# A change to a kernel

A Trainium2 kernel in raw Bass. Each change is traced through the code before it is run; then its result is given, and at the end why.

## The inputs

From the reference program:

~~~python
D_MODEL = 2048
BATCH = 1
SEQ = 256
DEPTH = 2
CHUNK = 64
EPS = 1e-6
D_MIX = D_MODEL
D_LRU = D_MIX // 2
LRU_BLOCKS = 16
LRU_BLOCK = D_LRU // LRU_BLOCKS
CONV_WIDTH = 4
LRU_C = 8.0
HEAD_DIM = 64
N_Q_HEADS = (D_MIX - D_LRU) // HEAD_DIM
N_KV_HEADS = 2
Q_PER_KV = N_Q_HEADS // N_KV_HEADS
Q_DIM = N_Q_HEADS * HEAD_DIM
KV_DIM = N_KV_HEADS * HEAD_DIM
IN_COLS = 2 * D_LRU + Q_DIM + 2 * KV_DIM
WINDOW = 128
WINDOW_CHUNKS = WINDOW // CHUNK
S5_GROUP = 16
S5_GROUPS = D_MODEL // S5_GROUP
S5_STATE = 64
D_FF = 4 * D_MODEL
N_EVEN = (DEPTH + 1) // 2
N_ODD = DEPTH // 2
NEG_INF = -1e30
kernel_name = "hybrid_rglru_swa_sink_s5_trunk"
~~~

The reference program's inputs, by name, type and shape:

~~~text
x: float32 [1, 256, 2048]
mix_norm_e: float32 [1, 2048]
w_in_e: float32 [1, 2048, 3328]
conv_w: float32 [1, 4, 1024]
conv_b: float32 [1, 1024]
lru_wa: float32 [1, 16, 64, 64]
lru_ba: float32 [1, 1024]
lru_wx: float32 [1, 16, 64, 64]
lru_bx: float32 [1, 1024]
lru_lambda: float32 [1, 1024]
q_gain: float32 [1, 64]
k_gain: float32 [1, 64]
sinks: float32 [1, 16]
w_out_e: float32 [1, 2048, 2048]
mix_norm_o: float32 [1, 2048]
s5_lam_re: float32 [1, 128, 64]
s5_lam_im: float32 [1, 128, 64]
s5_log_step: float32 [1, 128]
s5_b_re: float32 [1, 128, 64, 16]
s5_b_im: float32 [1, 128, 64, 16]
s5_c_re: float32 [1, 128, 16, 64]
s5_c_im: float32 [1, 128, 16, 64]
s5_d: float32 [1, 2048]
w_glu: float32 [1, 2048, 4096]
ffn_norm: float32 [2, 2048]
w_up: float32 [2, 2048, 8192]
w_down: float32 [2, 8192, 2048]
~~~

## The kernel

This version passes the check below. Parts that the changes do not touch are left out, as marked.

~~~python
from contextlib import ExitStack, contextmanager
import math
import concourse.bass as bass
from concourse import mybir
F32 = mybir.dt.float32
F32R = mybir.dt.float32r
ACT = mybir.ActivationFunctionType
ALU = mybir.AluOpType
AX = mybir.AxisListType
P = 128
D = 2048
L = 256
# ... lines 13 to 23 left out
FF = 4 * D
QTR = FF // D
UK = 4
NU = KC // UK
TW = 2 * P
NT = 64
TPC = 4
SH = 16
CT = 4
NC4 = L // CT
NSLOT = 6
S_IN, S_OUT, S_DIR, S_COS, S_SIN, S_ALL = 0, 512, 1024, 1280, 1536, 2048
# ... lines 36 to 42 left out
V_ALONE = 13
# ... lines 44 to 50 left out
P_GLU = P_MLP0 + 16 * QTR
# ... lines 52 to 61 left out
    def __init__(self, sem, value=0):
        self.sem, self.start, self.count, self.seen = sem, value, 0, 0
# ... lines 64 to 72 left out
    def wait(self, eng, n=1):
# ... lines 74 to 78 left out
def trips(eng, n, *per_trip):
    entry = [t.value for t, _ in per_trip]
    seen = [t.seen for t, _ in per_trip]
    with eng.Fori(0, n) as i:
        for (t, k), at in zip(per_trip, entry):
            t.start, t.count = at + i * k, 0
        yield i
        for (t, k), was in zip(per_trip, seen):
            assert t.seen - was == k, (t.sem, t.seen - was, k)
    for (t, k), at, was in zip(per_trip, entry, seen):
        t.start, t.count, t.seen = at + n * k, 0, was + n * k
def trunk_kernel(nc, x, mix_norm_e, w_in_e, conv_w, conv_b, lru_wa, lru_ba, lru_wx, lru_bx, lru_lambda,
# ... lines 91 to 94 left out
    with ctx:
        def sb(name, shape, dt=F32, on=ctx):
            return on.enter_context(nc.sbuf_tensor(name, shape, dt))
        def sem(name):
            return ctx.enter_context(nc.semaphore(name))
# ... lines 100 to 102 left out
        xT = sb("xT", [P, KC, L])
# ... lines 104 to 118 left out
        with ExitStack() as o:
            xin = sb("xin", [P, 2, D], on=o)
# ... lines 121 to 171 left out
        ident = sb("ident", [P, P])
# ... lines 173 to 186 left out
        ps = ctx.enter_context(nc.psum_tensor("ps", [P, 4, 512], F32))
        px = ctx.enter_context(nc.psum_tensor("px", [P, 4, 512], F32))
# ... lines 189 to 215 left out
        pair_read = sem("pair_read")
        hid_ready = sem("hid_ready")
        op_hi = sem("op_hi")
        a1_ready = sem("a1_ready")
# ... lines 220 to 224 left out
        rms_var = sem("rms_var")
# ... lines 226 to 260 left out
        expd = sem("expd")
        probs = sem("probs")
        p_t = sem("p_t")
        p_copied = sem("p_copied")
        att_o = sem("att_o")
        d_zero = sem("d_zero")
        d_loaded = sem("d_loaded")
        ct_mm = sem("ct_mm")
        ct_ready = sem("ct_ready")
        bp_ready = sem("bp_ready")
        cti_ident = sem("cti_ident")
        win_ready = sem("win_ready")
        kd1_ready = sem("kd1_ready")
        k_mm = sem("k_mm")
        kx_ready = sem("kx_ready")
        wout_ready = sem("wout_ready")
        uc_ready = sem("uc_ready")
        pp_zero = sem("pp_zero")
        last_squares = sem("last_squares")
        half_done = sem("half_done")
        half_crossed = sem("half_crossed")
# ... lines 282 to 288 stand in the diff
        s5_rot = sem("s5_rot")
        s5_z = sem("s5_z")
        s5_rho = sem("s5_rho")
        s5_g = sem("s5_g")
        s5_p = sem("s5_p")
        s5_sum = sem("s5_sum")
        s5_y = sem("s5_y")
        s5_ge = sem("s5_ge")
        s5_hi = sem("s5_hi")
        zeroed = sem("zeroed")
        block = ctx.enter_context(nc.Block())
        braw = bc[:, 0].rearrange("p k (j h) -> p k j h", h=SH)
        craw = bc[:, 1].rearrange("p k (c n) -> p k c n", c=KC)
        kshift = bc.rearrange("p w k (c n) -> p (w k) c n", c=KC)
        kdir = stg.rearrange("p b (c n) -> p (b c) n", n=TPC * HD)
        identg = ident.rearrange("p (t g h) -> p g t h", t=TPC, g=2)
        W = [s5w[:, k, :] for k in range(20)]
        step, a, hb, tmp, s2, c2, ac, ea, th = W[:9]
        lre, lim = lcol[:, 0, :], lcol[:, 1, :]
        em1, mask, t1, t2_, sinb, cosb, X, Y = W[9:17]
        cr, ci, n2 = coef[:, 0, :], coef[:, 1, :], W[19]
        S = [ls[:, k, :] for k in range(6)]
        def steps_of(c):
            return slice(TPC * c, TPC * c + TPC)
        def win_bank():
            return px[:, 0:2, 0:4 * (HD + SH)].rearrange("p b (t n) -> p b t n", t=2)
        def ct_bank():
            return px[:, 2, 0:2 * HD].rearrange("p (k n) -> p k n", k=2)
        def ct_of(c, k):
            return cti[:, c % 2, :, k * (HD + SH):k * (HD + SH) + SH]
        def v_bank(c):
            bank = ps[:, 1] if c % 2 and c < V_ALONE else px[:, 0]
            return bank.rearrange("p (t k n) -> p t k n", t=TPC, k=2)
        def y_bank():
            return px[:, 2, 0:L].rearrange("p (t n) -> p t n", t=TPC)
        def rho_bank():
            return px[:, 1, :].rearrange("p (t k n) -> p t k n", t=TPC, k=2)
        def g_bank():
            return px[:, 3, :].rearrange("p (t k n) -> p t k n", t=TPC, k=2)
# ... lines 328 to 334 left out
            return slot_of(c)[:, S_COS:S_SIN].rearrange("p (t n) -> p t n", t=TPC).unsqueeze(2)\
                .to_broadcast([P, TPC, 2, NC4])
        def sin_of(c):
            return slot_of(c)[:, S_SIN:S_ALL].rearrange("p (t k n) -> p t k n", t=TPC, k=2)
        root18 = pb[0:NH, 0].rearrange("p n q -> p (n q)")[:, 0:L]
        def out_unit(u):
            return (u // 2, 2 + u % 2) if u < 8 else (u % 4, (u - 8) // 4)
        def out_banks(p):
            b = 2 * ((P_OUT + p) % 2)
            return ps[:, b:b + 2, :] if p < 2 else px[:, 2 * (p - 2):2 * (p - 2) + 2, :]
        def squares_of(j, c):
            return pt[:, j % 2].rearrange("p n q -> p (n q)")[:, c * L:c * L + L]
        def wide_root(half):
            return px[:, half // 2, (half % 2) * L:(half % 2) * L + L]
        def operands_behind(j):
            return ((0, 1), (2, 3), (4, 5, 6), (7,))[j]
        def inputs_beside(c):
            return {0: (6,), 1: (7, 8), 2: (9,), 3: (10, 11), 4: (12,), 5: (13, 14), 6: (15,)}.get(c, ())
        def sum_bank(n):
            return px[:, 0 if n == 3 else 3, 0:L]
        def prepared_at(c):
            return 4 + 41 * c // 15
        def wide(t, s):
            return t[:, s].rearrange("p (k a) n -> p k (a n)", k=2)
        def turned_x(b, h):
            return px[:, 2 * (b % 2) + h, :]
        def block_banks(g0, b):
            return 2 * ((g0 + b) % 2)
        def gain(col):
            return pcol[:, bass.ds(col, 1)]
        def double_pairs(eng, n_pairs, body, *per_pair, first=0, last=0):
            for j in range(first):
                body(j, j % 2)
            mid = (n_pairs - first - last) // 2
            if mid:
                with trips(eng, mid, *per_pair) as i:
                    body(i * 2 + first, 0)
                    body(i * 2 + (first + 1), 1)
            for j in range(n_pairs - last, n_pairs):
                body(j, j % 2)
        @block.sync
        def _(sp):
            def load_pair(g, wide, row0, col0, turn=0):
                for s in range(NU):
                    if not (isinstance(g, int) and g == 0):
                        sp.wait_ge(lo_split, (g - 1) * NU + (s + 1))
                    src = wide[bass.ds(row0 + (s + turn) % NU * UK * P, UK * P), bass.ds(col0, TW)]
                    sp.dma_start(raw[:, s], src.rearrange("(c p) n -> p c n", p=P)).then_inc(landed[s], 16)
            def load_block(g, src, row0, col0):
                for u in range(2 * NU):
                    sp.wait_ge(lo_split, (g - 1) * NU + (u + 1))
                    rows = src[bass.ds(row0 + u * 2 * P, 2 * P), bass.ds(col0, 512)]
                    sp.dma_start(wide(raw, u % NU), rows.rearrange("(c p) n -> p c n", p=P)).then_inc(landed[u % NU], 16)
            def load_mlp(g0, layer, quarters=QTR, blocks=False):
                with sp.Fori(0, quarters) as q:
                    with sp.Fori(0, 8) as j:
                        load_pair(q * 16 + j + g0, w_up[layer], 0, q * D + j * TW)
                    if blocks:
                        with sp.Fori(0, 4) as b:
                            load_block(q * 16 + b * 2 + (g0 + 8), w_down[layer], q * D, b * 512)
                    else:
                        with sp.Fori(0, 8) as j:
                            load_pair(q * 16 + j + (g0 + 8), w_down[layer], q * D, j * TW)
            def load_x(b):
                sp.dma_start(xin[:, :, bass.ts(b, 512)], x[0].rearrange("(a p) d -> p a d", p=P)[:, :, bass.ts(b, 512)])\
# ... lines 400 to 418 left out
            for k, w in enumerate((lru_wa, lru_wx)):
                for h in range(2):
                    half = slice(64 * h, 64 * h + 64)
# ... lines 422 to 433 left out
            load_mlp(P_MLP0, 0, QTR - 1)
            g = P_MLP0 + 16 * (QTR - 1)
            with sp.Fori(0, 8) as j:
                load_pair(j + g, w_up[0], 0, j * TW + (QTR - 1) * D)
            for j in range(2):
                load_pair(g + 8 + j, w_down[0], (QTR - 1) * D, j * TW)
# ... lines 440 to 449 left out
            for j in range(2, 8):
                load_pair(g + 8 + j, w_down[0], (QTR - 1) * D, j * TW)
# ... lines 452 to 494 left out
            g = P_MLP1 + 16 * (QTR - 1) + 8
            for b in range(3):
                sp.wait_ge(pair_read, g + 2 * (b + 1))
                sp.dma_start(frames[:, :, bass.ts(b, 512)], xin[:, :, bass.ts(b, 512)]).then_inc(out_stored, 16)
            for h in range(2):
                sp.wait_ge(pair_read, g + 7 + h)
                sp.dma_start(frames[:, h, bass.ts(3, 512)], xin[:, h, bass.ts(3, 512)]).then_inc(out_stored, 16)
            sp.wait_ge(out_stored, 16 * 5)
        @block.tensor
        def _(pe):
            mm = nc.tensor.matmul
            pe.wait_ge(consts, 1)
            pe.wait_ge(gain_loaded, 16)
            nc.tensor.transpose(px[:, 3, 0:KC], prow[0:KC, :], ident[0:KC, 0:KC]).then_inc(gain_t, 1)
            def channels_major(i):
                pe.wait_ge(x_loaded[i // 2], 16)
                if i >= 3:
                    pe.wait_ge(x_copied, i - 2)
                    pe.wait_ge(a1_ready, i - 2)
                for c in range(2):
                    for a in range(2):
                        last = nc.tensor.transpose(px[:, i % 3, c * L + a * P:c * L + a * P + P],
                                                   xin[:, a, bass.ts(2 * i + c, P)], ident[:, :])
                last.then_inc(xt_done, 1)
            def first_unit(u):
                s, h = divmod(u, 2)
                pe.wait_ge(lo_split, u + 1)
                pe.wait_ge(a1_ready, 2 * (s + 1))
                for t in range(2):
                    for c in range(UK):
                        k = s * UK + c
                        cols = slice(t * P, t * P + P)
                        mm(ps[:, 2 * h + t, :], Wh[:, u % NU, c, cols], A1[:, k, :], start=(k == 0), stop=False)
# ... lines 528 to 534 stand in the diff
                        k = 2 * u + c
                        high = A2[:, k, h * P:h * P + P]
                        low = A2[:, k, L + h * P:L + h * P + P]
                        to = ps[:, d + h, :]
                        mm(to, high, wide(Wh, u % NU)[:, c], start=(k == 0), stop=False)
                        mm(to, high, wide(Wl, u % NU)[:, c], start=False, stop=False)
                        last = mm(to, low, wide(Wh, u % NU)[:, c], start=False, stop=(k == KC - 1))
                    return last
# ... lines 543 to 550 stand in the diff
                if by_halves:
                    last.then_inc(half_done, 1)
                    for u in range(NU, 2 * NU):
                        products(u, 1).then_inc(unit_done, 1)
            def pair(g, d, A, ready=None, base=0, per_unit=0, turn=0, beside=None, freed=None):
                b = 2 * d
                if freed is not None:
                    pe.wait_ge(pair_read, freed)
                elif not (isinstance(g, int) and g < 2):
                    pe.wait_ge(pair_read, g - 1)
                for s in range(NU):
                    pe.wait_ge(lo_split, g * NU + (s + 1))
                    if ready is not None:
                        pe.wait_ge(ready, base + per_unit * (s + 1))
                    for t in range(2):
                        for c in range(UK):
                            n = s * UK + c
                            k = (n + turn * UK) % KC
                            cols = slice(t * P, t * P + P)
                            mm(ps[:, b + t, :], Wh[:, s, c, cols], A[:, k, :], start=(n == 0), stop=False)
                            last = mm(ps[:, b + t, 0:L], Wl[:, s, c, cols], A[:, k, 0:L], start=False, stop=(n == KC - 1))
# ... lines 572 to 574 left out
            def halved_pair(g, d, A):
                pe.wait_ge(pair_read, g - 1)
                for t, s in ((0, 0), (0, 1), (0, 2), (1, 0), (1, 1), (0, 3), (1, 2), (1, 3)):
                    if t == 0:
                        pe.wait_ge(lo_split, g * NU + (s + 1))
                    for c in range(UK):
                        k = s * UK + c
                        cols = slice(t * P, t * P + P)
                        mm(ps[:, 2 * d + t, :], Wh[:, s, c, cols], A[:, k, :], start=(k == 0), stop=False)
                        last = mm(ps[:, 2 * d + t, 0:L], Wl[:, s, c, cols], A[:, k, 0:L],
# ... lines 585 to 593 left out
            def parameters():
                pe.wait_ge(gain_ready, 1)
                pe.wait_ge(par_loaded, 16 * N_PAR)
                row = px[:, 3]
                nc.tensor.transpose(row[:, 0:N_PCOL], prow[:, :], ident[0:N_PCOL, 0:N_PCOL])
                nc.tensor.transpose(row[:, 120:120 + N_PCOL2], prow2[:, :], ident[0:N_PCOL2, 0:N_PCOL2])
                nc.tensor.transpose(row[:, 146:146 + P], lrow[:, :], ident[:, :])
# ... lines 601 to 623 left out
            for a in range(2):
                last = mm(sum_bank(1)[:, bass.ts(a, P)], ones[:, :], sq[:, a, 0:P], start=True, stop=True)
            last.then_inc(rms_sum, 1)
            def head_sums(j):
                pe.wait_ge(qk_sq, j + 1)
                for c in range(2 if j < 4 else 1):
                    i = 2 * j + c
                    last = mm(px[0:NH, 3, L:2 * L], hsel[:, 16 - 2 * i:16 - 2 * i + NH], squares_of(j, c),
# ... lines 632 to 639 left out
            def values():
                for w in range(3):
                    last = nc.tensor.transpose(px[:, 2, w * P:w * P + P], kvT[:, 1, w * CH:w * CH + P], ident[:, :])
                last.then_inc(v_t, 1)
            def widen(i, half):
                return mm(px[:, half // 2, (half % 2) * L:(half % 2) * L + L],
                          rsel[:, 2 * i:2 * i + 2, :].rearrange("p h n -> p (h n)"), root_parts[:, :],
                          start=True, stop=True)
            def scores(i):
# ... lines 649 to 653 left out
                for n in range(NCH):
                    for h in range(2):
                        half = slice(64 * h, 64 * h + 64)
                        k0 = max(n - 1, 0) * CH
                        nk = P if n else CH
                        last = mm(px[half, i % 2, n * P:n * P + nk], qT[half, i, n * CH:n * CH + CH],
                                  kd[half, i // 4, k0:k0 + nk], start=True, stop=True)
                last.then_inc(scored, 1)
            def transpose_probs(i):
# ... lines 663 to 665 left out
                for n in range(NCH):
                    nk = P if n else CH
                    last = nc.tensor.transpose(px[0:nk, 2, n * P:n * P + P], pb[:, i % 2, n, 0:nk], ident[:, :])
                last.then_inc(p_t, 1)
            def weigh_values(i):
# ... lines 671 to 673 left out
                for n in range(NCH):
                    for h in range(2):
                        nk = P if n else CH
                        last = mm(px[64 * h:64 * h + 64, 3, n * CH:n * CH + CH],
# ... lines 678 to 680 left out
            def gates(c):
# ... lines 682 to 687 left out
                for k in range(2):
                    last = mm(px[:, c % 2, k * L:k * L + L], wax[:, k, c, :], xc[:, c, :], start=True, stop=True)
# ... lines 690 to 716 left out
            for u in range(4 * NU):
                p, s = out_unit(u)
                if u == 0:
                    pe.wait_ge(pair_read, P_OUT - 1)
                if u == 2:
                    pe.wait_ge(pair_read, P_OUT)
# ... lines 723 to 728 left out
                for t in range(2):
                    for c in range(UK):
                        k = s * UK + c
                        cols = slice(t * P, t * P + P)
# ... lines 733 to 736 left out
            for j in range(4):
                pair(P_OUT + 4 + j, (P_OUT + j) % 2, A2, freed=P_OUT + 1 + j if j < 2 else None)
# ... lines 739 to 747 left out
            def s5_rows_and_kernels(c):
# ... lines 749 to 755 left out
                for t in range(TPC):
                    for k in range(2):
                        for g in range(2):
                            own = slice(64 * g, 64 * g + 64)
# ... lines 760 to 772 left out
            def mlp(g0, a1_at, a1_unit, a2_at, norm, hook):
                def up(j, d, q=0, quarter0=True):
                    pair(q * 16 + j + g0, (g0 + d) % 2, A1, a1_ready, a1_at, a1_unit)
                    if quarter0 and isinstance(j, int) and j == 0:
                        channel_sum(norm)
                def down(j, d, q=0):
                    pair(q * 16 + j + (g0 + 8), (g0 + d) % 2, A2, a2_ready, q * 8 + a2_at, 2)
                for q in range(QTR - 1):
# ... lines 781 to 786 left out
                for j in range(8):
                    up(j, j % 2, QTR - 1, False)
                for j in range(7):
                    down(j, j % 2, QTR - 1)
                halved_pair((QTR - 1) * 16 + 7 + (g0 + 8), (g0 + 7) % 2, A2)
            mlp(P_MLP0, 8, 2, 16, 2, prepare)
            def s5_in(c):
                pe.wait_ge(us_ready, c + 1)
                pe.wait_ge(rows_loaded[c % NSLOT], 16 * (c // NSLOT + 1))
                if c == 1:
                    pe.wait_ge(pair_read, P_GLU)
# ... lines 798 to 801 left out
                for t in range(TPC):
                    for k in range(2):
                        for g in range(2):
                            own = slice(64 * g, 64 * g + 64)
# ... lines 806 to 809 left out
            def s5_out(c):
# ... lines 811 to 814 left out
                for t in range(TPC):
                    for g in range(2):
                        own = slice(64 * g, 64 * g + 64)
                        mm(y_bank()[own, t, :], direct[own, t], us[own, c, t, :], start=True, stop=False)
                    for k in range(2):
                        for g in range(2):
                            own = slice(64 * g, 64 * g + 64)
# ... lines 822 to 825 left out
            def position_sum(squares, first, last):
                for j in range(CT):
                    done = mm(sum_bank(3)[:, 0:NC4], comb[:, (CT - j) % CT:(CT - j) % CT + P], squares[:, j::CT],
                              start=first and j == 0, stop=last and j == CT - 1)
# ... lines 830 to 837 left out
            pe.wait_ge(rms_var, 3)
            def glu_piece(n):
                u, t = divmod(n, 2)
                s, d = glu_unit(u)
                if n == 0:
                    pe.wait_ge(pair_read, P_GLU)
# ... lines 844 to 848 left out
                for c in range(UK):
                    k = s * UK + c
                    cols = slice(t * P, t * P + P)
                    mm(ps[:, 2 * d + t, :], Wh[:, u % NU, c, cols], A2[:, k, :], start=(k == 0), stop=False)
                    last = mm(ps[:, 2 * d + t, 0:L], Wl[:, u % NU, c, cols], A2[:, k, 0:L],
                              start=False, stop=(k == KC - 1))
                if t == 1:
                    last.then_inc(unit_done, 1)
            s5_in(0)
            s5_in(1)
            for c in range(1, KC):
                if c + 1 < KC:
                    s5_in(c + 1)
                if c >= 2:
                    s5_out(c - 2)
                if c >= 10:
                    glu_piece(c - 10)
            s5_out(KC - 2)
            glu_piece(6)
            s5_out(KC - 1)
            for n in range(7, 4 * NU):
                glu_piece(n)
# ... lines 871 to 894 stand in the diff
            fn = nc.scalar.activation
            act.dma_start(prow[0:KC, :], mix_norm_e[0].rearrange("(c p) -> c p", p=P)).then_inc(gain_loaded, 16)
            hi = Tally(op_hi)
            xf = Tally(x_final)
            hid = Tally(hid_ready)
            var = Tally(rms_var)
            root = Tally(rms_root)
            gate = Tally(gated)
            act.preload_act_table(ACT.Copy)
            def split(g, s):
                act.wait_ge(landed[s], (g + 1) * 16)
                if not (isinstance(g, int) and g == 0):
                    act.wait_ge(unit_done, (g - 1) * NU + (s + 1))
                fn(Wh[:, s], raw[:, s], ACT.Copy).then_inc(hi_split, 1)
            def cross_terms(d, banks=None):
                banks = ps[:, 2 * d:2 * d + 2, :] if banks is None else banks
                fn(cross[:, d], banks[:, :, L:2 * L], ACT.Copy).then_inc(crossed, 1)
            def pair(g, d, nxt=True, before=None, beside=None, late=0):
                if nxt:
                    for s in range(NU - late):
# ... lines 915 to 917 left out
                if before:
                    before()
# ... lines 920 to 927 left out
            def operand_from_x(j, col):
                xf.wait(act)
                for c in range(2):
                    last = fn(A1[:, bass.ds(j * 2 + c, 1), 0:L], xT[:, bass.ds(j * 2 + c, 1), :], ACT.Copy,
                              scale=gain(j * 2 + (col + c)))
                hi.inc(last)
            act.wait_ge(gain_ready, 1)
            for i in range(KC // 2):
                act.wait_ge(xt_done, i + 1)
                src = px[:, i % 3, :].rearrange("p (c t) -> p c t", c=2)
                fn(xT[:, 2 * i:2 * i + 2, :], src, ACT.Copy).then_inc(x_copied, 1)
                for c in range(2):
                    last = fn(A1[:, 2 * i + c, 0:L], src[:, c], ACT.Copy, scale=gain(G_MIX0 + 2 * i + c))
                hi.inc(last)
# ... lines 942 to 944 left out
            for a in range(2):
                if a:
                    act.wait_ge(x_squares, a)
                fn(la.rearrange("p c t -> p (c t)"), xin[:, a, :], ACT.Square, accum_out=xsq[:, a:a + 1]).then_inc(x_squares, 1)
# ... lines 949 to 968 left out
            def softmax_exp(i):
# ... lines 970 to 973 left out
                for n in range(NCH):
                    nk = P if n else CH
                    fn(pb[:, d, n, 0:nk], px[:, d, n * P:n * P + nk], ACT.Exp, bias=am[:, d, 1, n:n + 1],
                       scale=HD ** -0.5, accum_out=am[:, d, 2, n:n + 1])
                fn(am[:, d, 3, :], am[:, d, 1, :], ACT.Exp, bias=scol[:, NT + i:NT + i + 1]).then_inc(expd, 1)
            def copy_probs(i):
                d = i % 2
                act.wait_ge(p_t, i + 1)
                fn(pt[0:64, d, 0, :], px[0:64, 2, 0:P], ACT.Copy)
                fn(pt[:, d, 1:NCH, :], px[:, 2, P:NCH * P].rearrange("p (n q) -> p n q", n=NCH - 1), ACT.Copy)\
                    .then_inc(p_copied, 1)
            def attended(i):
# ... lines 986 to 988 left out
                hi.inc(fn(A2[:, LC + i, 0:L], px[:, 3, 0:L], ACT.Copy))
# ... lines 990 to 992 left out
            def gates(c):
                act.wait_ge(gates_mm, c + 1)
                fn(lr[:, c], px[:, c % 2, 0:L], ACT.Sigmoid, bias=pcol2[:, C_BA + c:C_BA + c + 1])
                fn(li[:, c], px[:, c % 2, L:2 * L], ACT.Sigmoid, bias=pcol2[:, C_BX + c:C_BX + c + 1])\
                    .then_inc(gates_sg, 1)
            def beside(n):
# ... lines 999 to 1001 left out
                if n == SLOT_Q:
                    act.wait_ge(kd_ready, 1)
                    fn(kd[64:P, 0, :], kvT[0:64, 0, :], ACT.Copy).then_inc(kd_moved, 1)
                    fn(kd[0:64, 1, :], kvT[64:P, 0, :], ACT.Copy).then_inc(kd_moved, 1)
# ... lines 1006 to 1030 left out
            def lru_high(h):
                act.wait_ge(lru_u, LC)
                for c in range(4 * h, 4 * h + 4):
                    act.wait_ge(lru_y, c + 1)
                    hi.inc(fn(A2[:, c, 0:L], gT[:, c], ACT.Copy))
# ... lines 1036 to 1057 left out
            for j in range(4):
                pair(P_OUT + 4 + j, (P_OUT + j) % 2, before=lambda: act.wait_ge(x_final, j + 3))
                for i in operands_behind(j):
                    operand_from_x(i, G_FF0)
            def half_cross_terms(d, n):
                act.wait_ge(half_done, n)
                fn(cross[:, d, 0], ps[:, 2 * d, L:2 * L], ACT.Copy).then_inc(half_crossed, 1)
            def rest_cross_terms(g, d):
                act.wait_ge(unit_done, (g + 1) * NU)
                fn(cross[:, d, 1], ps[:, 2 * d + 1, L:2 * L], ACT.Copy).then_inc(crossed, 1)
            def mlp(g0, hook, last_hook):
                def up(j, d, q=0, quarter0=True, beside=None):
                    pair(q * 16 + j + g0, (g0 + d) % 2, beside=beside,
                         before=rms if quarter0 and isinstance(j, int) and j == 0 else None)
                    hid.wait(act)
                    c = (g0 + d) % 2
                    hi.inc(fn(A2[:, bass.ds(j * 2, 2), 0:L], cross[:, c], ACT.Copy))
                def down(j, d, q=0, nxt=True, beside=None, late=0):
                    pair(q * 16 + j + (g0 + 8), (g0 + d) % 2, nxt=nxt, beside=beside, late=late)
                for q in range(QTR - 1):
# ... lines 1078 to 1081 left out
                double_pairs(act, 8, lambda j, d: up(j, d, QTR - 1, False), (hi, 2), (hid, 2))
                xf.skip(8 * (QTR - 1))
                for j in range(7):
                    down(j, j % 2, QTR - 1, beside=lambda s: last_hook(j, s))
                g, d = (QTR - 1) * 16 + 7 + (g0 + 8), (g0 + 7) % 2
# ... lines 1087 to 1093 left out
            def s5_c_columns(c):
# ... lines 1095 to 1098 left out
                for k, sign in enumerate((1.0, -1.0)):
                    last = fn(ct_of(c, k), ct_bank()[:, k].rearrange("p (t h) -> p t h", t=TPC), ACT.Copy, scale=sign)
                last.then_inc(ct_ready, 1)
            def s5_b_rows(c):
# ... lines 1103 to 1105 left out
                fn(stg[:, c % 2, S_IN:S_OUT].rearrange("p (b t n) -> p b t n", b=2, t=2),
                   win_bank()[:, :, :, SH:SH + 2 * HD], ACT.Copy).then_inc(win_ready, 1)
# ... lines 1108 to 1113 left out
            def scaled_input(j, s):
                if j >= 1 and s == 2:
# ... lines 1116 to 1121 left out
                    for k in range(2):
                        last = fn(uc[:, b, k], xT[:, 2 * i + k, :].rearrange("p (n j) -> p j n", j=CT), ACT.Copy,
# ... lines 1124 to 1129 left out
            def s5_decay(c):
                if c == 0:
                    fn(rho_bank()[:, :, :, 0], ones[:, 0:2 * TPC].rearrange("p (t k) -> p t k", t=TPC), ACT.Copy, scale=0.0)
                else:
                    act.wait_ge(s5_g, c)
                fn(rho_bank()[:, :, :, 1:NC4],
                   rho4[:, steps_of(c)].unsqueeze(2).unsqueeze(3).to_broadcast([P, TPC, 2, NC4 - 1]), ACT.Copy)\
# ... lines 1137 to 1142 left out
            def s5_high(c):
                act.wait_ge(y_loaded[c % 4], 16 * (c // 4 + 1))
                fn(A2[:, c, 0:L], yt[:, c % 4, :], ACT.Copy).then_inc(s5_hi, 1)
# ... lines 1146 to 1165 left out
            def glu_gate(j, c):
                act.wait_ge(pair_read, j + (P_GLU + 1))
                gate.inc(fn(cross[:, c], cross[:, c], ACT.Sigmoid))
                xf.wait(act)
                for k in range(2):
                    last = fn(A1[:, bass.ds(j + (k - 1), 1), 0:L], xT[:, bass.ds(j + (k - 1), 1), :], ACT.Copy,
                              scale=gain(j + (G_FF1 + k - 1)))
                hi.inc(last)
            def glu(j, d):
                c = (P_GLU + d) % 2
                pair(j + P_GLU, c)
                if d == 1:
                    glu_gate(j, c)
            split(P_GLU + 2, 0)
            split(P_GLU + 2, 1)
            act.wait_ge(unit_done, (P_GLU + 2) * NU - 1)
            cross_terms(P_GLU % 2)
            split(P_GLU + 2, 2)
            act.wait_ge(unit_done, (P_GLU + 2) * NU)
            cross_terms((P_GLU + 1) % 2)
            split(P_GLU + 2, 3)
            glu_gate(1, (P_GLU + 1) % 2)
            with trips(act, 7, (hi, 1), (xf, 1), (gate, 1)) as i:
                glu(i * 2 + 2, 0)
                glu(i * 2 + 3, 1)
            def token_mlp(g0):
                def up(j, d, q=0):
                    pair(q * 16 + j + g0, (g0 + d) % 2,
                         before=rms if isinstance(q, int) and q == 0 and isinstance(j, int) and j == 0 else None)
# ... lines 1195 to 1209 stand in the diff
                    double_pairs(act, 8, lambda j, d: up(j, d, q + 1), (hi, 2), (hid, 2))
                    downs(q + 1)
                double_pairs(act, 8, lambda j, d: up(j, d, QTR - 1), (hi, 2), (hid, 2))
                downs(QTR - 1, 7)
            token_mlp(P_MLP1)
        @block.vector
        def _(dve):
            tt, ts, stt = nc.vector.tensor_tensor, nc.vector.tensor_scalar, nc.vector.scalar_tensor_tensor
            seq = Tally(dve_seq)
            hi = Tally(op_hi)
            sums = Tally(rms_sum)
            root = Tally(rms_root)
            gate = Tally(gated)
            def link(ins):
                seq.inc(ins)
                seq.again(dve)
            def split(g, s):
                dve.wait_ge(hi_split, g * NU + (s + 1))
                tt(Wl[:, s], raw[:, s], Wh[:, s].bitcast(F32), ALU.subtract).then_inc(lo_split, 1)
            def parameters():
                dve.wait_ge(par_t, 1)
                row = px[:, 3]
# ... lines 1232 to 1236 left out
                link(nc.vector.tensor_reduce(idm[:, :], ident.rearrange("p (g h j) -> p j h g", g=2, j=CT)[:, CT - 1], AX.X,
# ... lines 1238 to 1241 left out
            nc.vector.tensor_copy(pcol[:, 0:KC], px[:, 3, 0:KC]).then_inc(gain_ready, 1)
            dve.wait_ge(gain_ready, 1)
            for i in range(KC // 2):
                hi.wait(dve)
                dve.wait_ge(x_copied, i + 1)
                src = px[:, i % 3, :].rearrange("p (c t) -> p c t", c=2)
# ... lines 1248 to 1251 left out
                last.then_inc(a1_ready, 1)
# ... lines 1253 to 1264 left out
            def rms():
                sums.wait(dve)
                ts(nv[:, :], sum_bank(sums.value), 1.0 / D, EPS, ALU.mult, ALU.add).then_inc(rms_var, 1)
# ... lines 1268 to 1270 left out
            def pair(g, d, nxt=True, before=None, beside=None, dest=None, late=0, after=None):
# ... lines 1272 to 1276 left out
                if before:
                    before()
                evict(g, d, dest, after=after)
            def evict(g, d, dest=None, banks=None, after=None):
                dve.wait_ge(crossed, g + 1 if after is None else after)
                banks = ps[:, 2 * d:2 * d + 2, :] if banks is None else banks
                tt(cross[:, d] if dest is None else dest, banks[:, :, 0:L], cross[:, d], ALU.add).then_inc(pair_read, 1)
                dve.wait_ge(pair_read, g + 1)
# ... lines 1285 to 1287 left out
            def residual(j, d):
                xs = xT[:, bass.ds(j * 2, 2), :]
                tt(xs, xs, cross[:, d], ALU.add).then_inc(x_final, 1)
            def operand_from_x(j, col):
                hi.wait(dve)
                for c in range(2):
                    k = bass.ds(j + c, 1)
                    last = stt(A1[:, k, L:2 * L], xT[:, k, :], gain(j + (col + c)), A1[:, k, 0:L].bitcast(F32),
                               ALU.mult, ALU.subtract)
                last.then_inc(a1_ready, 1)
# ... lines 1298 to 1337 left out
            for half in range(2):
                ts(sq[:, half, 0:P], ident[:, :], xsq[:, half:half + 1], None, ALU.mult).then_inc(squared, 4)
# ... lines 1340 to 1356 left out
            def softmax_max(i):
                d = i % 2
                dve.wait_ge(scored, i + 1)
                s = px[:, d, :].rearrange("p (n k) -> p n k", n=NCH)
# ... lines 1361 to 1372 left out
            def attended(i):
                hi.wait(dve)
                tt(A2[:, LC + i, L:2 * L], px[:, 3, 0:L], A2[:, LC + i, 0:L].bitcast(F32), ALU.subtract)\
# ... lines 1376 to 1378 left out
            def beside(n):
                if n == SLOT_SUM:
                    dve.wait_ge(qk_sum, 5)
                    ts(nv[0:NH, :], px[0:NH, 3, L:2 * L], 1.0 / HD, EPS, ALU.mult, ALU.add).then_inc(qk_var, 1)
                    dve.wait_ge(v_t, 1)
                    nc.vector.tensor_copy(vw[:, :, :], px[:, 2, 0:3 * P].rearrange("p (w n) -> p w n", w=3))\
# ... lines 1385 to 1429 left out
            def decay_gain(h):
                c = slice(4 * h, 4 * h + 4)
                dve.wait_ge(lru_sq, h + 1)
                stt(lt[:, c], la[:, c], 1.0, lt[:, c], ALU.add, ALU.mult).then_inc(lru_m2, 1)
            def lru_input(h):
                c = slice(4 * h, 4 * h + 4)
# ... lines 1436 to 1446 left out
            def lru_low(h):
                for c in range(4 * h, 4 * h + 4):
                    hi.wait(dve)
# ... lines 1450 to 1481 left out
            def up(g0, j, d, q=0, quarter0=True, beside=None, after=None):
                c = (g0 + d) % 2
                pair(q * 16 + j + g0, c, beside=beside, after=after,
                     before=rms if quarter0 and isinstance(j, int) and j == 0 else None)
                link(tt(cross[:, c], cross[:, c], rs2, ALU.mult))
                stt(cross[:, c], cross[:, c], 0.0, cross[:, c], ALU.max, ALU.mult).then_inc(hid_ready, 1)
                hi.wait(dve)
                k = bass.ds(j * 2, 2)
                tt(A2[:, k, L:2 * L], cross[:, c], A2[:, k, 0:L].bitcast(F32), ALU.subtract).then_inc(a2_ready, 1)
            def mlp(g0, hook):
                def down(j, d, q=0, beside=None):
                    c = (g0 + d) % 2
                    pair(q * 16 + j + (g0 + 8), c, beside=beside)
                    residual(j, c)
                def halved_down(j, d):
                    c = (g0 + d) % 2
                    g = (QTR - 1) * 16 + j + (g0 + 8)
                    split(g + 1, 0)
                    split(g + 1, 1)
                    for h in range(2):
                        xs = xT[:, 2 * j + h, :]
                        dve.wait_ge(crossed if h else half_crossed, g + 1 if h else 1)
                        tt(cross[:, c, h], ps[:, 2 * c + h, 0:L], cross[:, c, h], ALU.add).then_inc(pair_read if h else half_read, 1)
                        dve.wait_ge(pair_read if h else half_read, g + 1 if h else 1)
                        tt(xs, xs, cross[:, c, h], ALU.add).then_inc(x_final if h else half_final, 1)
                        dve.wait_ge(x_final if h else half_final, 8 * QTR + 8 if h else 1)
                        tt(cross[:, c, h], xs, xs, ALU.mult).then_inc(last_squares, 1)
                for q in range(QTR - 1):
                    for j in range(8):
                        up(g0, j, j % 2, q, q == 0, beside=lambda s: hook(q * 16 + j, s))
                    for j in range(8):
                        down(j, j % 2, q, beside=lambda s: hook(q * 16 + 8 + j, s))
                double_pairs(dve, 8, lambda j, d: up(g0, j, d, QTR - 1, False), (hi, 2), (seq, 2))
                double_pairs(dve, 8, lambda j, d: halved_down(j, d) if isinstance(j, int) and j == 7 else down(j, d, QTR - 1),
                             last=2)
            def token_mlp(g0):
# ... lines 1518 to 1546 stand in the diff
                        dve.wait_ge(win_ready, c + 1)
                        dve.wait_ge(kd1_ready, c + 1)
                        to = kx[:, c].rearrange("p (b t h) -> p b t h", b=2, t=2)
                        diagonal = kd1[:, c % 2].rearrange("p (b t) h -> p b t h", b=2)
                        link(tt(to, win_bank()[:, :, :, 0:SH], diagonal, ALU.add))
                        tt(to, win_bank()[:, :, :, SH + 2 * HD:2 * SH + 2 * HD], to, ALU.add).then_inc(kx_ready, 1)
            mlp(P_MLP0, prepare)
            sums.wait(dve)
            ts(nv[:, 0:NC4], sum_bank(3)[:, 0:NC4], 1.0 / D, EPS, ALU.mult, ALU.add).then_inc(rms_var, 1)
            root.wait(dve)
            inv_root(nv[:, 0:NC4], rss[:, :], nw[:, 0:NC4], done=rss_ready)
            split(P_GLU, 2)
            split(P_GLU, 3)
            def s5_rotate(c):
                dve.wait_ge(s5_v, c + 1)
                dve.wait_ge(rest_loaded[c % NSLOT], 16 * (c // NSLOT + 1))
                if c >= 2:
                    dve.wait_ge(s5_z, c - 1)
                tt(ab[:, c % 2, 0], v_bank(c), cos_of(c), ALU.mult)
                tt(ab[:, c % 2, 1], v_bank(c), sin_of(c), ALU.mult).then_inc(s5_rot, 1)
            def s5_scan(c):
# ... lines 1568 to 1571 left out
                nc.vector.tensor_tensor_scan(px[:, 3, :], px[:, 1, :], zb[:, c % 2].rearrange("p t k n -> p (t k n)"),
# ... lines 1573 to 1586 left out
            def glu_gate(j, c):
                gate.wait(dve)
                link(tt(cross[:, c], cross[:, c], cross[:, 1 - c], ALU.mult))
                xs = xT[:, bass.ds(j - 1, 2), :].rearrange("p c (n i) -> p c i n", i=CT)
# ... lines 1591 to 1604 left out
            with trips(dve, 7, (hi, 1), (seq, 1), (gate, 1)) as i:
# ... lines 1606 to 1609 left out
        def _(pool):
            tt = nc.gpsimd.tensor_tensor
            seq = Tally(pool_seq)
            xf = Tally(x_final)
            def link(ins):
                seq.inc(ins)
                seq.again(pool)
            link(nc.gpsimd.memset(ident[:, :], 0.0))
# ... lines 1618 to 1623 left out
            nc.gpsimd.affine_select(out=ident[:, :], in_=ident[:, :], compare_op=ALU.not_equal, fill=1.0, base=0,
                                    pattern=[[-1, P]], channel_multiplier=1).then_inc(consts, 1)
            pool.wait_ge(consts, 1)
            def rows(col, src, n):
# ... lines 1628 to 1630 left out
            rows(G_MIX1, mix_norm_o[0], KC)
            rows(G_FF0, ffn_norm[0], KC)
            rows(G_FF1, ffn_norm[1], KC)
            rows(C_D, s5_d[0], KC)
            for k in range(4):
                rows(C_CW + k * LC, conv_w[0, k], LC)
            rows(C_CB, conv_b[0], LC)
# ... lines 1638 to 1648 left out
            link(nc.gpsimd.tensor_copy(rsel[:, :, :], ident[0:NP2, 0:NH].unsqueeze(2).to_broadcast([NP2, NH, HD])))
            link(nc.gpsimd.tensor_copy(root_parts[:, :], ident[0:NP2, P - 1:P].to_broadcast([NP2, L])))
            nc.gpsimd.tensor_copy(rsel[32:NP2], ident[32:NP2, 32:NP2].unsqueeze(2).to_broadcast([NH, NH, HD]))\
# ... lines 1652 to 1664 left out
            def ts(o, i, s, op):
                link(nc.gpsimd.tensor_scalar(o, i, s, None, op))
# ... lines 1667 to 1731 left out
            for j in range(4):
                c = slice(2 * j, 2 * j + 2)
# ... lines 1734 to 1741 left out
            def norm_squares(count, skip):
# ... lines 1743 to 1745 left out
                with trips(pool, KC // 2, (xf, 1), (seq, 1), (sqd, 1)) as i:
                    xf.wait(pool)
                    add_squares(xT[:, bass.ds(i * 2, 2), :])
# ... lines 1749 to 1781 left out
            for i in range(KC // 2):
                xf.wait(pool)
                add_squares(xT[:, 2 * i:2 * i + 2, :])
# ... lines 1785 to 1839 left out
            def c_powers(c):
# ... lines 1841 to 1844 left out
                to = stg[:, c % 2, S_OUT:S_DIR].rearrange("p (t k h i) -> p t k h i", t=TPC, k=2, i=CT)
# ... lines 1846 to 1849 left out
                tt(to[:, :, 0], t4[:, 0], t4[:, 1], ALU.add)
                tt(to[:, :, 1], t4[:, 2], t4[:, 3], ALU.subtract).then_inc(wout_ready, 1)
# ... lines 1852 to 1855 left out
            for g in range(2):
                own = slice(64 * g, 64 * g + 64)
                nc.gpsimd.tensor_copy(cti[own, :, :, SH:SH + HD].rearrange("p b t n -> p (b t) n"),
                                      ident[own, own].unsqueeze(1).to_broadcast([64, 2 * TPC, HD])).then_inc(cti_ident, 1)
# ... lines 1860 to 1894 left out
            xf.skip(8 * (QTR - 1))
            zero_squares()
            for i in range(KC // 2 - 1):
                xf.wait(pool)
                add_squares(xT[:, 2 * i:2 * i + 2, :])
# ... lines 1900 to 1957 left out
~~~

## The check

Each version is built for the chip and then run in the instruction-level simulator with its race detector on. The run must end, and the outputs must be finite and agree with the reference within bounds. A version can fail by a data race, a semaphore race, a deadlock, NaN or inf, wrong values, a read of memory that it has not written, or a refusal by the build. The simulator fills memory that was never written with NaN and refuses most reads of bytes that still belong to an earlier tile.

## Change 1, to the kernel above

~~~diff
--- before.py
+++ after.py
@@ -282,7 +282,7 @@
         half_read = sem("half_read")
         half_final = sem("half_final")
         x_turned = sem("x_turned")
-        x_moved = sem("x_moved")
+        x_added = sem("x_added")
         rss_ready = sem("rss_ready")
         us_ready = sem("us_ready")
         s5_v = sem("s5_v")
@@ -528,7 +528,7 @@
                         last = mm(ps[:, 2 * h + t, 0:L], Wl[:, u % NU, c, cols], A1[:, k, 0:L],
                                   start=False, stop=(k == KC - 1))
                 last.then_inc(unit_done, 1)
-            def token_block(g, d, at, freed, before=None, by_halves=False):
+            def token_block(g, d, at, freed, by_halves=False):
                 pe.wait_ge(pair_read, freed)
                 def products(u, h):
                     for c in range(2):
@@ -543,8 +543,6 @@
                 for u in range(2 * NU):
                     pe.wait_ge(lo_split, g * NU + (u + 1))
                     pe.wait_ge(a2_ready, at + (u + 1))
-                    if u == 0 and before:
-                        before()
                     last = products(u, 0)
                     if not by_halves or u < NU:
                         products(u, 1).then_inc(unit_done, 1)
@@ -871,24 +869,31 @@
             for g in range(P_GLU + 2, P_MLP1):
                 pair(g, g % 2, A2)
             def token_mlp(g0, a1_at, a1_unit, a2_at, norm):
-                def turn_x(b):
-                    if b >= 2:
-                        pe.wait_ge(x_moved, b - 1)
+                def turn_x(q):
+                    pe.wait_ge(a1_ready, a1_at + a1_unit * NU)
+                    if q >= 2:
+                        pe.wait_ge(x_added, q - 1)
                     for h in range(2):
                         for c in range(4):
-                            last = nc.tensor.transpose(turned_x(b, h)[:, c * P:c * P + P], xT[:, 4 * b + c, h * P:h * P + P],
-                                                       ident[:, :])
+                            for f in range(2):
+                                rows = slice(64 * f, 64 * f + 64)
+                                last = nc.tensor.transpose(turned_x(q, h)[:, c * P + 64 * f:c * P + 64 * f + 64],
+                                                           xT[rows, 4 * q + c, h * P:h * P + P], ident[rows, rows])
                     last.then_inc(x_turned, 1)
                 for q in range(QTR):
+                    if q:
+                        turn_x(q)
                     for j in range(8):
                         g = q * 16 + j + g0
                         pair(g, g % 2, A1, a1_ready, a1_at, a1_unit, freed=g - 2 if q and j == 0 else None)
                         if q == 0 and j == 0:
                             channel_sum(norm)
+                            pe.wait_ge(rms_var, 4)
+                            turn_x(0)
                     for b in range(4):
                         g = q * 16 + (g0 + 8 + 2 * b)
                         token_block(g, block_banks(g0, b), q * 8 + a2_at, g - 2 if b else g - 1,
-                                    before=(lambda: turn_x(b)) if q == 0 else None, by_halves=q == QTR - 1 and b == 3)
+                                    by_halves=q == QTR - 1 and b == 3)
             token_mlp(P_MLP1, 16, 2, 64, 4)
         @block.scalar
         def _(act):
@@ -1195,15 +1200,10 @@
                     hid.wait(act)
                     c = (g0 + d) % 2
                     hi.inc(fn(A2[:, bass.ds(j * 2, 2), 0:L], cross[:, c], ACT.Copy))
-                def move_x(b):
-                    act.wait_ge(x_turned, b + 1)
-                    fn(xin[:, :, bass.ts(b, 512)], px[:, 2 * (b % 2):2 * (b % 2) + 2, :], ACT.Copy).then_inc(x_moved, 1)
                 def downs(q, n=8):
                     for j in range(n):
                         for s in range(NU):
                             split(q * 16 + (g0 + 9 + j), s)
-                            if isinstance(q, int) and q == 0 and j % 2 == 0 and s == 1:
-                                move_x(j // 2)
                 double_pairs(act, 8, up, (hi, 2), (hid, 2), first=2)
                 downs(0)
                 with trips(act, QTR - 2, (hi, 8), (hid, 8)) as q:
@@ -1518,29 +1518,39 @@
                 def token_up(j, d, q=0):
                     up(g0, j, d, q, isinstance(q, int) and q == 0, after=q * 8 + j + (g0 + 1))
                 def block_read(b, h, q):
-                    to = xin[:, h, bass.ts(b, 512)]
-                    tt(to, ps[:, block_banks(g0, b) + h, :], to, ALU.add).then_inc(pair_read, 1)
+                    to, bank = xin[:, h, bass.ts(b, 512)], ps[:, block_banks(g0, b) + h, :]
+                    if q:
+                        tt(to, bank, to, ALU.add).then_inc(pair_read, 1)
+                    else:
+                        nc.vector.tensor_copy(to, bank).then_inc(pair_read, 1)
+                def add_x(q):
+                    dve.wait_ge(x_turned, q + 1)
+                    for h in range(2):
+                        to = xin[:, h, bass.ts(q, 512)]
+                        last = tt(to, turned_x(q, h), to, ALU.add)
+                    last.then_inc(x_added, 1)
                 def downs(q):
+                    if q:
+                        add_x(q)
                     for b in range(4):
                         g = q * 16 + (g0 + 8 + 2 * b)
-                        last = isinstance(q, int) and q == QTR - 1 and b == 3
+                        last = q == QTR - 1 and b == 3
                         for u in range(NU if last else 2 * NU):
                             split(g + 1 + u // NU, u % NU)
+                        if q and b == q:
+                            dve.wait_ge(x_added, q + 1)
                         if last:
                             dve.wait_ge(half_done, 2)
                             block_read(b, 0, q)
                         dve.wait_ge(unit_done, (g + 2) * NU)
-                        if isinstance(q, int) and q == 0:
-                            dve.wait_ge(x_moved, b + 1)
                         for h in range(1 if last else 0, 2):
                             block_read(b, h, q)
-                double_pairs(dve, 8, token_up, (hi, 2), (seq, 2), first=2)
-                downs(0)
-                with trips(dve, QTR - 2, (hi, 8), (seq, 8)) as q:
-                    double_pairs(dve, 8, lambda j, d: token_up(j, d, q + 1), (hi, 2), (seq, 2))
-                    downs(q + 1)
-                double_pairs(dve, 8, lambda j, d: token_up(j, d, QTR - 1), (hi, 2), (seq, 2))
-                downs(QTR - 1)
+                        if q == 0 and b == 0:
+                            dve.wait_ge(pair_read, g + 2)
+                            add_x(0)
+                for q in range(QTR):
+                    double_pairs(dve, 8, lambda j, d: token_up(j, d, q), (hi, 2), (seq, 2), first=0 if q else 2)
+                    downs(q)
             def prepare(n, s):
                 for c in range(KC):
                     if n == prepared_at(c) + 2 and s == 2:
~~~

### Trace

1. The diff, in order.
   - Semaphore `x_moved` becomes `x_added`.
   - `token_block` loses `before` and its call.
   - PE `turn_x(q)` now waits on `a1_ready`, and for q>=2 on `x_added`. It splits each 128-row transpose into two 64-row ones, into `px` banks 2*(q%2)+h.
   - It is called at the head of quarters 1..3. For quarter 0 it comes after `channel_sum` and `rms_var >= 4`.
   - ACT loses `move_x`, the old writer of `xin` from `px`.
   - DVE `block_read` copies for q=0 and adds otherwise. New `add_x(q)` adds the turned x into `xin` block q. The `x_moved` wait goes and an `x_added` wait comes. The quarter loop is unrolled in Python.

2. Names. Is any use of `x_moved` left? Its two waits and its one increment stand in removed lines, and the printed remainder has none. `before` is gone from both signature and call. Nothing dangles.

3. Does PE hang at `pe.wait_ge(rms_var, 4)`? The pair g0 has already issued all its `unit_done` increments, so ACT's and DVE's splits of g0+1 can go on. DVE then runs `before`, which waits for `rms_sum` from `channel_sum` and increments `rms_var`. `sum_bank(3)` belongs to the third value and `sum_bank(4)` to this one, so 4 is the right count. DVE does not need PE's next pair first, so the wait is met.

4. Are the banks free? The sum for norm 4 is in `px[:, 3]`. Its reader is the `ts` that increments `rms_var`, waited for before `turn_x(0)` and hence before `turn_x(1)` uses banks 2 and 3. Turn 0 uses banks 0 and 1, whose third sum was read before `rms_var` 3. Turn 2 reuses 0 and 1 after `x_added >= 1`, which is `add_x(0)`. Turn 3 reuses 2 and 3 after `x_added >= 2`, which is `add_x(1)`. Reuse against DVE is closed.

5. Is `xT` final when turned? The wait is 16 + 2*4 = 24 on `a1_ready`, the last low half of the operands made from x. DVE increments it after the residual write and the read of that chunk. Both uses are covered.

6. Who writes `xin` before `add_x` reads it? In quarter 0, b=0, the copies write columns 0:512 and raise `pair_read` to g+2. The next line waits for g+2 and `add_x(0)` adds. Blocks 1, 2, 3 are written by their own q=0 copies. `add_x(1)` comes after eight `evict` calls, each waiting on `pair_read` at g+1, later than those copies. The same holds for 2 and 3. No unwritten read.

7. Is DVE's read of block 0 in quarter 1 ordered behind `add_x(0)`? There is no direct wait on `x_added`, since `b == q` is false at b=0. Block 1's copies follow `add_x(0)` on the DVE queue, and their `pair_read` counts are waited for by the evictions of quarter 1. The Trainium skill's tensor and PSUM pages call the VectorE queue strict FIFO, so a later instruction's completion covers the earlier one. For blocks 1, 2, 3 in their own quarters, `wait_ge(x_added, q + 1)` stands before the read: 2, 3, 4. In q=3, b=3 it also precedes the half read on `half_done`. Closed.

8. Does a cycle form at the quarter heads? `turn_x(2)` needs `add_x(0)`, which needs turn 0 and the reads of quarter 0, block 0. `turn_x(3)` needs `add_x(1)`, which needs turn 1, issued at the head of quarter 1, and DVE's finished ups there. All are earlier PE work. Stores wait for `pair_read` g+2, g+4, g+6, g+7, g+8 in quarter 3, after each block's x was added.

9. Do the tallies survive the unrolling? In q=0 two pairs are explicit and three trips take (hi,2),(seq,2). In q>=1 there are four trips. Each up contributes one `hi` wait and one `link`, so two per trip agree with the assertion. ACT's loop still produces eight `op_hi` per quarter. The lambda runs at once with its own q. Agreement holds.

10. Shapes of the split transposes. Input is [64, 128], output [128, 64], identity `ident[rows, rows]` is [64, 64] on the same partitions. f=0 fills columns 128c..128c+63 and f=1 the next 64, which is channel order. All four c fill 512 fp32, one bank. `turned_x` and block q of `xin` both mean channels 512q..512q+511, so the values are in place. The operands are fp32 throughout.

11. What do the two halves do in the array? For q=0, h=0, c=0: f=0 has its operands on partitions 0:64, the row tile at row 0. f=1 has them on 64:128, the row tile at row 64. Both write partitions 0:128 of bank `px[:, 0]`, so all four quadrants, in disjoint columns. No wait stands between them, nor before c=1, f=0. Does issue order on the one PE queue keep them apart? The Trainium skill on tensor tiling says matmuls in distinct row groups run concurrently, starting about 4 ns apart. Its PSUM page says different row tiles may not access one bank at a time, that software must keep them apart, and that two such writes to one bank and quadrant raise the collision, with error at four or more fp32 columns. Here there are 64 columns.

12. Is the access of the same kind as the other half-array code? `scores` pairs partitions `half` of `qT` with `px[half, ...]`, and the direct term pairs `own` with `y_bank()[own, ...]`. Their row tiles write different quadrants. The removed version used the full 128 rows, one row tile. The new pair writes the same quadrants, so the quadrant separation that clears those does not apply. Disjoint columns do not help, as bank and quadrant are the unit.

13. Weighing. Semaphore counts, bank reuse against DVE, `xin` ordering, shapes and loop tallies close. The fault left is step 11: back-to-back transposes from row tiles 0 and 64 into one `px` bank over the same quadrants, 8 pairs in each of 4 turns, on every schedule. Whether the detector models row-tile concurrency is not printed, which leaves real room for a pass. If it does, the first turn in quarter 0 should be met first, as a PSUM bank conflict.

Verdict before the run: it fails with a data race (chance of passing: 42 in 100).

### Result

The version failed with a data race.

~~~text
PsumBankConflict: PSUM bank conflict (core 0): PE WRITE(px) and the earlier PE WRITE(px) both use PSUM bank 4, partitions 0-31, and nothing orders them: the earlier instruction is PE instruction #7748 and engine PE is only synchronized with PE instructions through #7747. PSUM collision: two Tensor Engine matmuls from different row tiles (stationary operands at SBUF partitions 0 and 64, tiling mode 64x128) write the same PSUM bank quadrant (partitions 0-127 and 0-127) without ordering. The PE array runs different row tiles of one tiling mode concurrently; on trn2 this is NRT error 1004 (PSUM_COLLISION) at 4 or more fp32 columns per matmul and silently wrong sums at 1-2 columns.
Prior Instruction I-9681 :  PE Matmult wait:S[a1_ready]>=24 out=[dt.float32@px_set:[[2048, 128], [1, 64]]] in=[dt.float32@ident_set:[[128, 64], [1, 64]], dt.float32@xT_set:[[4096, 64], [1, 128]]] start_tensor_calc=True stop_tensor_calc=True is_transpose=True tile_size=(64, 128) tile_position=(0, 0) 
Current Instruction I-9682 :  PE Matmult out=[dt.float32@px_set+64:[[2048, 128], [1, 64]]] in=[dt.float32@ident_set+8256:[[128, 64], [1, 64]], dt.float32@xT_set+262144:[[4096, 64], [1, 128]]] start_tensor_calc=True stop_tensor_calc=True is_transpose=True tile_size=(64, 128) tile_position=(64, 0) 
~~~

## Trying a fix

Step 11 found this fault: #7747 and #7748, I-9681 and I-9682, are `f=0` and `f=1` from partitions 0 and 64 into `px[:, 0]`, reported as bank 4. A repair needs one row tile per bank; a 128-row transpose supplies it without another semaphore.

~~~diff
--- before.py
+++ after.py
@@ -876,8 +876,6 @@
                     for h in range(2):
                         for c in range(4):
-                            for f in range(2):
-                                rows = slice(64 * f, 64 * f + 64)
-                                last = nc.tensor.transpose(turned_x(q, h)[:, c * P + 64 * f:c * P + 64 * f + 64],
-                                                           xT[rows, 4 * q + c, h * P:h * P + P], ident[rows, rows])
+                            last = nc.tensor.transpose(turned_x(q, h)[:, c * P:c * P + P], xT[:, 4 * q + c, h * P:h * P + P],
+                                                       ident[:, :])
                     last.then_inc(x_turned, 1)
                 for q in range(QTR):
~~~

Each transpose now starts at partition 0 with all 128 rows, so writes into one bank share a row tile and keep queue order. Output columns, `x_turned` counts and the new addition on DVE stay as they were. The remaining risk lies behind the first fault: the copies and additions into `xin`, whose order in quarter 1, block 0 rests on later `pair_read` counts, and px readers on left-out lines. The printed waits close these, so a pass is likely. Chance of passing: 87 in 100.

The patched version passed the check.

The pass confirms that 128-row transposes remove the collision; the order in quarter 1, block 0 passed too (not run on a chip). The patch cures the fault and gives up only the split into 64-row halves; the additions on DVE stay. "A repair needs one row tile per bank" is too strict, since an ordering wait between the halves would also mend the fault. "The printed waits close these" says too much: they cannot close the `px` readers on left-out lines, for which only the pass speaks. The numbers in the cause are misread: "#7748" is the earlier instruction, I-9681, and "#7747" is the last PE instruction synchronized with.

## Why change 1 failed

The Trainium skill's PSUM page gives the rule: different row tiles of one tiling mode may not write one bank and quadrant unordered, and disjoint columns do not help. Before the change, each transpose read all 128 rows with `ident[:, :]`, so one row tile wrote each bank and queue order was enough. A chip would be harmed too: the PSUM page gives error 1004 at four or more fp32 columns (not run on a chip).

The trace in hindsight. Step 11 decided it: "the row tile at row 0" and "the row tile at row 64", both writing all four quadrants of `px[:, 0]` with no wait between. Step 12 rightly sets these writes apart from `scores`, whose halves write different quadrants. Recounted: 16 + 2 * 4 = 24 on `a1_ready`, three trips after two explicit ups, and 2 * 4 = 8 pairs per turn, all as written. The first result settles the doubt in step 13, "Whether the detector models row-tile concurrency": it does. The patched version's pass agrees with steps 7 and 8 on the order of `xin` and the absence of a cycle. Steps 3 and 5 rest partly on left-out lines in the bodies of `channel_sum`, the DVE `pair` and the operand code. Step 4 leaves out that `v_bank` and `rho_bank` use `px` banks 0 and 1 again after the third sum; the calls of their readers are on left-out lines, so the printed code alone does not close that reuse.

To carry over. When a change splits a full-height transpose or matmul into parts that start at different SBUF partitions, check that parts from different row tiles do not write the same PSUM bank and quadrant unordered, even in disjoint columns.
